# A change to a kernel

A Trainium2 kernel in Tile. Each change is traced through the code before it is run; then its result is given, and at the end why.

## The inputs

From the reference program:

~~~python
D_MODEL = 1024
BATCH = 1
SEQ = 1024
DEPTH = 2
N_MIXERS = 2
N_ATTN_LAYERS = (DEPTH + 1) // 2
N_HGRN_LAYERS = DEPTH // 2
ATTN_HEAD_DIM = 64
ATTN_HEADS = D_MODEL // ATTN_HEAD_DIM
DILATED_PATTERNS = ((128, 1), (512, 4), (2048, 16))
N_GROUPS = len(DILATED_PATTERNS)
ROPE_THETA = 10000.0
HGRN_EXPAND = 128
HGRN_HEADS = D_MODEL // HGRN_EXPAND
HGRN_DK = HGRN_EXPAND
HGRN_DV = D_MODEL // HGRN_HEADS
HGRN_CHUNK = 64
D_FF = 4 * D_MODEL
LN_EPS = 1e-5
RMS_EPS = 1e-6
DEEPNORM_ALPHA = (2 * DEPTH) ** 0.25
DEEPNORM_BETA = (8 * DEPTH) ** -0.25
kernel_name = 'hybrid_dilated_attn_hgrn2_deepnorm'
F32 = jnp.float32
_drawn_inputs = setup_inputs
def setup_inputs(seed: int = 0) -> dict:
    key = jax.random.key(seed)
    ks = jax.random.split(key, 13)
    d_attn_in = N_GROUPS * 3 * ATTN_HEADS * ATTN_HEAD_DIM
    d_attn_out = ATTN_HEADS * ATTN_HEAD_DIM
    d_hgrn_in = 2 * HGRN_HEADS * HGRN_DK + HGRN_HEADS * HGRN_DV
    d_hgrn_out = HGRN_HEADS * HGRN_DV
    nrm = lambda k, shape, scale: jax.random.normal(k, shape, F32) * scale
    return {
        'x': nrm(ks[0], (BATCH, SEQ, D_MODEL), 1.0),
        'attn_w_in': nrm(ks[1], (N_ATTN_LAYERS, D_MODEL, d_attn_in), D_MODEL ** -0.5),
        'attn_w_out': nrm(ks[2], (N_ATTN_LAYERS, d_attn_out, D_MODEL), d_attn_out ** -0.5 * DEEPNORM_BETA),
        'hgrn_w_in': nrm(ks[3], (N_HGRN_LAYERS, D_MODEL, d_hgrn_in), D_MODEL ** -0.5),
        'hgrn_w_out': nrm(ks[4], (N_HGRN_LAYERS, d_hgrn_out, D_MODEL), d_hgrn_out ** -0.5 * DEEPNORM_BETA),
        'hgrn_norm_g': 1.0 + nrm(ks[5], (N_HGRN_LAYERS, d_hgrn_out), 0.02),
        'lb_logits': nrm(ks[6], (DEPTH, HGRN_HEADS * HGRN_DK), 0.1),
        'ln_mix_g': 1.0 + nrm(ks[7], (DEPTH, D_MODEL), 0.02),
        'ln_mix_b': nrm(ks[8], (DEPTH, D_MODEL), 0.02),
        'ln_ffn_g': 1.0 + nrm(ks[9], (DEPTH, D_MODEL), 0.02),
        'ln_ffn_b': nrm(ks[10], (DEPTH, D_MODEL), 0.02),
        'ffn_w_up': nrm(ks[11], (DEPTH, D_MODEL, D_FF), D_MODEL ** -0.5),
        'ffn_w_down': nrm(ks[12], (DEPTH, D_FF, D_MODEL), D_FF ** -0.5 * DEEPNORM_BETA),
    }
def setup_inputs(seed=0):
    import zlib
    import numpy as np
    out = dict(_drawn_inputs(seed))
    spreads = {}
    factors = {'hgrn_norm_g': 60.239, 'lb_logits': 8.0}
    for name, (base, spread) in spreads.items():
        noise = np.random.default_rng([zlib.crc32(name.encode()), seed]).standard_normal(out[name].shape)
        drawn = base * np.exp(spread * noise) if base else spread * noise
        out[name] = __import__('jax').numpy.asarray(drawn.astype(out[name].dtype))
    for name, factor in factors.items():
        out[name] = (out[name] * factor).astype(out[name].dtype)
    return out
~~~

## The kernel

This version passes the check below. Parts that the changes do not touch are left out, as marked.

~~~python
import math
from contextlib import ExitStack
import concourse.bass as bass
import concourse.tile as tile
from concourse import mybir
from concourse.masks import make_identity
from concourse._compat import with_exitstack
F32 = mybir.dt.float32
F32R = mybir.dt.float32r
U8 = mybir.dt.uint8
AF = mybir.ActivationFunctionType
ALU = mybir.AluOpType
AX = mybir.AxisListType
P = 128
D = 1024
S = 1024
# ... lines 17 to 27 left out
CH = 64
CL = 64
NCH = S // CH
# ... lines 31 to 33 left out
SPILL = (6, 5)
NKA = (6, 6)
EARLY = (2, 0)
NAHEAD = 8
# ... lines 38 to 42 left out
HOLD = 5
LOADDN = 8
SPLITDN = 2
SPLIT3 = 4
SHIFT = 4
AHEADDN = 4
LOADW = 8
# ... lines 50 to 59 stand in the diff
VISITS = {(2, 1): ((3, 8), (11, 14), (15, 18)), (0, 2): ((3, 6), (8, 11), (13, 18)),
          (1, 0): ((3, 6), (8, 11), (12, 15), (17, 20))}
VISITS_END = {(2, 1): ((3, 7), (10, 13), (14, 17)), (0, 2): ((5, 8), (9, 12), (13, 18)),
              (1, 0): ((6, 9), (11, 14), (15, 17), (18, 20))}
ROPE = {(2, 1): (((-5, -3, -2, -1), (4, 7, 7, 8)), ((-2, 0, 1, 2), (5, 8, 9, 9))),
        (0, 2): (((-5, -3, -2, -1), (4, 7, 8, 8)), ((-2, 0, 1, 2), (5, 10, 11, 11))),
        (1, 0): (((-5, -3, -2, -1), (4, 8, 8, 8)), ((-2, 0, 1, 2), (5, 10, 11, 11)))}
ROPE_END = {(0, 2): (((-3, -1, 0, 0), (3, 4, 5, 5)), ((-1, 1, 2, 3), (4, 7, 8, 9))),
# ... lines 68 to 98 left out
):
    nc = tc.nc
    cp = ctx.enter_context(tc.tile_pool(name="cp", bufs=1))
    up = ctx.enter_context(tc.tile_pool(name="up", bufs=NSLOT))
    wp = ctx.enter_context(tc.tile_pool(name="wp", bufs=4))
    sp = ctx.enter_context(tc.tile_pool(name="sp", bufs=4))
    ps = ctx.enter_context(tc.tile_pool(name="ps", bufs=1, space=bass.MemoryType.PSUM))
    dp = ctx.enter_context(tc.tile_pool(name="dp", bufs=1, space=bass.MemoryType.DRAM))
    def U(name, dt=F32):
        return up.tile([P, 1024], dt, name=name, tag="u")
    mm_next = [0]
    def bank(tag, name):
        if tag == "mm":
            tag = f"mm{mm_next[0] % 3}"
            mm_next[0] += 1
        return ps.tile([P, 512], F32, name=name, tag=tag, bufs={"s": 2, "pt": 2}.get(tag, 1))
    def small(shape, name, bufs=4, dt=F32):
        return sp.tile(shape, dt, name=name, tag=name, bufs=bufs)
    act = nc.scalar.activation
    class in_order:
        def __init__(self, engines, loose=()):
            self.engines, self.loose = engines, loose
        def __enter__(self):
            self.first = len(nc.cur_bb.bb.instructions)
        def __exit__(self, *_):
            before = {}
            for i in list(nc.cur_bb.bb.instructions)[self.first:]:
                if i.engine in self.engines and i.name not in self.loose:
                    if i.engine in before:
                        tc.add_manual_dep(i, before[i.engine], mybir.DependencyInfo(
                            mybir.DependencyClass.NoSync, mybir.DependencyReason.DATA), reason="in_order")
                    before[i.engine] = i.name
            self.last = before
    def behind(f, names):
        def g():
            first = len(nc.cur_bb.bb.instructions)
# ... lines 135 to 141 left out
    ident = cp.tile([P, P], F32, name="ident")
# ... lines 143 to 147 left out
    one = cp.tile([P, 1], F32, name="one")
    nc.gpsimd.memset(one, 1.0)
    def split(raw, hi, lo):
        act(hi, raw, AF.Copy)
        nc.vector.tensor_sub(lo, raw, hi.bitcast(F32))
    def w_load(ap, name):
        raw = U(name + "r")
        nc.sync.dma_start(raw, ap)
        hi = U(name + "h", F32R)
        lo = U(name + "l", F32R)
        split(raw, hi, lo)
        return hi, lo
    class XT:
        def __init__(self, name):
            self.hi = [U(name + "h", F32R) for _ in range(NK // 2)]
            self.lo = [U(name + "l", F32R) for _ in range(NK // 2)]
# ... lines 164 to 191 left out
    def ln_math(z, gB, bB, store=None):
        st = small([P, 2, 6], "lnst")
# ... lines 194 to 214 left out
    def z_tr(z, tags=("pt", "pt")):
        out_ = []
        for j in range(2):
            pt = bank(tags[j], "lnpt")
# ... lines 219 to 223 left out
    def put(his, los, src, c, eng=None):
        src = src.rearrange("p (k c) -> p k c", c=P)
        for i in range(2):
            hi = his[i].rearrange("p (k c) -> p k c", c=512)[:, :, c]
            lo = los[i].rearrange("p (k c) -> p k c", c=512)[:, :, c]
# ... lines 229 to 233 left out
        for j, pt in enumerate(z_tr(z, ("pt", "s"))):
            put(x_.hi[2 * j:2 * j + 2], x_.lo[2 * j:2 * j + 2], pt, c)
    class Fast:
        def __init__(self, name):
            self.name, self.parts, self.raw, self.seen = name, {}, {}, []
# ... lines 239 to 251 left out
        def add(self, t, z):
            half, c = t // 4, slice((t % 4) * P, (t % 4) * P + P)
            first = not self.seen or self.seen[0] == half
# ... lines 255 to 257 left out
            def scratch(n):
                return wp.tile([P, 512], F32, name=f"fs{n}", tag="p" if n % 2 else "pts")
# ... lines 260 to 295 left out
    def attention(pre):
# ... lines 297 to 307 left out
        ORDERS = ((2, 1, 6, 7, 4, 5, 3), (3, 5, 1, 6, 7, 4, 2))
        seq = [(gi, i, j) for gi in range(len(groups)) for i in ORDERS[gi % 2] for j in range(len(groups[gi]))]
        begin_of = [min(n for n, q in enumerate(seq) if q[0] == gi) for gi in range(len(groups))] + [len(seq)]
        L, R = slice(0, 512), slice(512, 1024)
# ... lines 312 to 334 left out
        def split_x(i, src):
            hi = [U("xh", F32R) for _ in range(2)]
            lo = [U("xl", F32R) for _ in range(2)]
# ... lines 338 to 378 left out
        raw, H = {}, {}
        def load_w(n):
            if n >= len(seq):
                return
            gi, i, j = seq[n]
            if gi == 0 and i in (2, 1):
                c = R if i == 2 else L
                if i == 2:
                    raw[gi, j, 0] = U("wa")
                nc.sync.dma_start(raw[gi, j, 0][:, c], w_attn[pairs[gi][j][0]][:, c])
                return
            for half in {1: (0,), 2: (0,), 6: (0, 1), 7: (0, 1), 3: (0, 1), 5: (1,), 4: (1,)}[i]:
                if (gi, j, half) not in raw:
                    raw[gi, j, half] = U("w" + "ab"[half])
                    nc.sync.dma_start(raw[gi, j, half], w_attn[pairs[gi][j][half]])
# ... lines 394 to 428 left out
        def sums_ahead(n):
            for k in (n, n + 2):
                if back_first(k):
                    gi, _, j = seq[k]
# ... lines 433 to 461 left out
        class Inner:
            def __init__(self, u, hold):
                self.pr, self.g = units[u]
                self.u, self.hold = u, hold
                self.chunks = [tuple(range(8))] if self.g == 2 else [(0, 1, 2, 3), (4, 5, 6, 7)]
                self.at_, self.p, self.pt, self.s = {}, {}, {}, {}
                self.sS = small([P, 2, 2, 8], "stats", 4)
# ... lines 469 to 562 left out
            def pv(self, c):
# ... lines 564 to 582 left out
                for b in self.chunks[c]:
# ... lines 584 to 587 left out
                    for i in range(nb):
                        kb = b - nb + 1 + i
# ... lines 590 to 602 left out
            def stats(self):
                pt = bank("o", "mpt")
# ... lines 605 to 679 left out
        oN = []
        fill = {}
        def at(slot, f, first=False):
            fill.setdefault(slot, []).insert(0 if first else len(fill.get(slot, [])), f)
        ep, acc, part = {}, {}, {}
# ... lines 685 to 690 left out
        def product(n):
            gi, i, j = seq[n]
            back = gi % 2
            begin, end = (i in (3, 5, 1, 2), i in (3, 5, 4, 2)) if back else (i in (2, 1, 5), i in (2, 4, 3))
# ... lines 695 to 697 left out
            hi, lo = opT[m_of(n)]
# ... lines 699 to 705 left out
            kind, u = groups[gi][j]
# ... lines 707 to 782 left out
        pend = []
# ... lines 784 to 812 left out
        for gi, items in enumerate(groups):
# ... lines 814 to 817 left out
            kind = tuple(units[u][1] for u in us)
            todo = [(u, c) for u in us for c in range(1 if units[u][1] == 2 else 2)]
# ... lines 820 to 866 left out
        order = in_order((mybir.EngineType.PE, mybir.EngineType.DVE, mybir.EngineType.Activation), loose)
# ... lines 868 to 870 left out
        first = load_x("21")
        next(first)
        load_w(0)
        for _ in first:
# ... lines 875 to 934 left out
        DVE, POOL = mybir.EngineType.DVE, mybir.EngineType.Pool
        end = {DVE: order.last[DVE]}
# ... lines 937 to 939 left out
        mine = [[lambda: w[0]().vtrans(0, "pt")], [lambda: w[0]().vtrans(1, "pt")], [lambda: w[0]().pv(0), lambda: w[1]().vtrans(0, "pt")],
# ... lines 941 to 943 left out
                [lambda: w[2]().pv(1), lambda: muls[p6][NMIX + 4]()], [lambda: w[3]().vtrans(0, "pt"), lambda: muls[p6][NMIX + 5]()],
                [lambda: w[3]().vtrans(1, "pt"), lambda: tails[p6]()],
                [lambda: w[3]().pv(0)], [lambda: w[3]().pv(1)]]
        last = [[lambda k=k: muls[p7][k]()] for k in range(NMIX, NMIX + 6)]
        last.append([lambda: tails[p7]()])
        lists = [done[k:k + 1] + (mine[k] if k < len(mine) else []) for k in range(max(len(done), len(mine)))] + last
        return oN, lists, {DVE: last_low[0]}
    class Out:
        def __init__(self, w_dram, name, mixer):
            self.w_dram, self.name, self.mixer = w_dram, name, mixer
            self.w, self.raw, self.xo = {}, {}, [None, None]
        def load_w(self, k):
            raw = U("wor")
            self.w[k] = (U("woh", F32R), U("wol", F32R), raw)
            self.split_w(k, 0)
        def pre_steps(self, oN):
            for k in range(PREA):
                self.load(k, oN, 0)
                raw = U("wor")
                self.w[k] = (None, None, raw)
                nc.sync.dma_start(raw[:, :512], self.w_dram[k][:, :512])
            def steps():
                for k in range(PREA):
                    raw = self.w[k][2]
                    hi, lo = U("woh", F32R), U("wol", F32R)
                    self.w[k] = hi, lo, raw
                    split(raw[:, :512], hi[:, :512], lo[:, :512])
# ... lines 971 to 974 left out
        def split_w(self, k, dm):
            hi, lo, raw = self.w[k]
            c = slice(dm * 512, dm * 512 + 512)
            nc.sync.dma_start(raw[:, c], self.w_dram[k][:, c])
            split(raw[:, c], hi[:, c], lo[:, c])
            if dm == 1:
                self.w[k] = (hi, lo)
        def load(self, k, oN, h):
            if k >= SPILL[self.mixer]:
                self.raw[k] = oN[k]
                return
            self.raw[k] = U("onr")
            c = slice(h * 512, h * 512 + 512)
            nc.sync.dma_start(self.raw[k][:, c], oN[k][:, c])
        def split_k(self, k, h):
# ... lines 990 to 998 stand in the diff
        w = pr.w
        xo = pr.xo
        name = pr.name
        split_k = pr.split_k
        for k in range(NK):
            a[k] = (lambda t, k=k: xo[t // 4].h(k, slice((t % 4) * P, (t % 4) * P + P)),
                    lambda t, k=k: xo[t // 4].l(k, slice((t % 4) * P, (t % 4) * P + P)))
        nka = NKA[pr.mixer]
        def operands():
            for k in range((PREA, NPRE)[pr.mixer], nka):
                pr.load(k, oN, 0)
                pr.load_w(k)
# ... lines 1011 to 1015 left out
        def load_z(t):
            while len(z) <= min(t, 7):
                zt = U("z")
                nc.sync.dma_start(zt, resid(len(z)))
                z.append(zt)
        load_z(2)
        parts = {}
        total = max(len(fill), 1)
        count = [0, 0]
        ticks = 3 * nka + 5 * 7
        def tick():
            count[0] += 1
            while fill and count[1] * ticks < count[0] * total:
                for f in fill.pop(0):
                    f()
                count[1] += 1
        def stage_a(tiles, ks):
            os = [bank("mm", "pmm") for _ in tiles]
            for k in ks:
                for (t, dm), o in zip(tiles, os):
                    rows(o, a, w, t, dm, (k,), k == ks[0], k == ks[-1])
                    tick()
            for (t, dm), o in zip(tiles, os):
                c = slice(dm * 512, dm * 512 + 512)
                nc.vector.scalar_tensor_tensor(z[t][:, c], z[t][:, c], ALPHA, o, op0=ALU.mult, op1=ALU.add)
# ... lines 1041 to 1113 left out
    def ffn(li, xf, late, res, gB_ap, bB_ap, last, pre=None, mid=None, side=None):
        hd = hds[li]
        SRC = ("A11", "A12", "S4", "A22", "S1", "S2", "S3")
        NB = ("11", "21", "22", "T4", "T1", "T2", "T3")
        NP = NFF // 2
        v = nc.vector
        L, R = slice(0, 512), slice(512, 1024)
        seq = [(p, i) for p in range(NAHEAD) for i in (1, 2)]
        seq += [(p, i) for p in range(NAHEAD) for i in (6, 5, 7, 4, 3)]
        seq += [(p, i) for p in range(NAHEAD, NP) for i in (1, 6, 2, 7, 5, 4, 3)]
        raw, comb, H = {}, {}, {}
        st = [{} for _ in range(NP)]
        def key(p, half, i):
# ... lines 1127 to 1191 left out
        def product_up(n):
            p, i = seq[n]
            o, w, b = acc(p, i), H.pop((p, i)), NB[i - 1]
            begin, end = i in (1, 6, 5, 4), i in (2, 7, 4, 3)
# ... lines 1196 to 1217 left out
                    v.tensor_add(c22, st[p]["C"], u3)
# ... lines 1219 to 1280 left out
        def split_down(n):
# ... lines 1282 to 1285 left out
            first = len(nc.cur_bb.bb.instructions)
# ... lines 1287 to 1322 left out
        def product_down(n):
# ... lines 1324 to 1330 left out
            begin, end = j == 0 and i in (1, 5, 6, 2), j == NP - 1 and i in (1, 2, 3, 4)
# ... lines 1332 to 1338 left out
        z, sb, norm, todo = {}, {}, {}, []
# ... lines 1340 to 1360 left out
        def after(n):
# ... lines 1362 to 1370 left out
            if j == NP - 1:
# ... lines 1372 to 1391 left out
                elif i == 2:
# ... lines 1393 to 1398 left out
                    else:
                        todo.extend([None] * 17)
                elif qs == PASS[0]:
                    for q in qs:
                        plus(q, R, x_[q])
                    if last:
                        todo.extend([None, lambda: norm_of(0), None, None, None, None, lambda: norm_of(1), None])
                    else:
                        todo.extend([None, lambda: tr(6), None, lambda: norm_of(0), None, None, None,
                                     lambda: tr(7), None, lambda: norm_of(1), None, None, None])
                elif qs == PASS[1]:
                    plus(qs[0], R, x_[qs[0]])
                    todo.extend([None, lambda: norm_of(2)])
                    if pre:
                        todo.append(pre)
                else:
                    plus(qs[0], R, x_[qs[0]])
                    while todo:
                        f = todo.pop(0)
# ... lines 1418 to 1420 left out
            elif todo:
                f = todo.pop(0)
# ... lines 1423 to 1425 left out
        def beside(rate):
            credit[0] += rate if side else 0
            while credit[0] >= 1:
                credit[0] -= 1
                next(side, None)
# ... lines 1431 to 1436 left out
        order = in_order((mybir.EngineType.PE, mybir.EngineType.DVE, mybir.EngineType.SP, ))
        for n in range(len(seq)):
            if n == 2 * NAHEAD:
                order.__enter__()
            load_up(n + LOADUP)
            if n + AHEADDN >= len(seq):
                split_down(n + AHEADDN - len(seq))
# ... lines 1444 to 1450 stand in the diff
            while done < (n + SPLITAH if n + SPLITAH < 2 * NAHEAD else max(n + SPLITUP, 2 * NAHEAD - 1)) + 1:
                split_up(done)
                done += 1
            if n + LOADDN >= len(seq):
                load_down(n + LOADDN - len(seq))
        low_up()
        order.__exit__()
        order = in_order((mybir.EngineType.DVE,))
        order.__enter__()
        for n in range(len(steps)):
            if n == NP:
                order.__exit__()
            if mid and n >= 3 * NP:
                next(mid, None)
# ... lines 1465 to 1468 left out
            beside(SIDE_DOWN.get(steps[n][0], 0))
# ... lines 1470 to 1474 left out
    def hgrn_consts(hc):
        lg = cp.tile([P, 2, 8], F32, name="lg")
        before = [i.name for i in nc.cur_bb.bb.instructions if i.engine == mybir.EngineType.SP][-1]
# ... lines 1478 to 1491 left out
        act(e, e, AF.Exp)
# ... lines 1493 to 1506 left out
        def safe_ln(src, name):
            t = c8(name)
            v.tensor_scalar(t, src, 1e-18, None, op0=ALU.max)
            act(t, t, AF.Ln)
            return t
        def cut(t, src, name):
# ... lines 1513 to 1516 left out
            v.tensor_scalar(m, m, -1.0, 1e30, op0=ALU.add, op1=ALU.mult)
            v.tensor_add(t, t, m)
        lbm = c8("lbm")
        v.tensor_scalar(lbm, lb, 1e-18, None, op0=ALU.max)
        yield
        C = safe_ln(oml, "C")
        yield
        dd = c8("dd")
        v.tensor_scalar(dd, oml, -1.0, 1.0, op0=ALU.mult, op1=ALU.add)
# ... lines 1526 to 1532 left out
        v.tensor_mul(C, C, dd)
        v.tensor_mul(iz, iz, lb)
        v.tensor_sub(C, C, iz)
        yield
        yield from cut(C, oml, "Cm")
# ... lines 1538 to 1540 left out
        cm = cp.tile([P, 512], U8, name="cm")
        cmf = wp.tile([P, 512], F32, name="cmf", tag="p")
        nc.sync.dma_start(cmf, cmask)
        v.tensor_copy(cm, cmf)
        hc.extend((lbm, C, g, cm))
    class Gates:
        FORM = {5: 0, 6: 1, 7: 2, 3: 3}
        def __init__(self):
            self.d = dp.tile([12, 4, P, 1024], F32, name="gwd")
            v = [[("v", i, k) for k in range(4)] for i in (1, 2, 6, 7, 5, 4, 3)]
            self.seq = v[0] + [("g", 0, 2), ("g", 1, 2)] + v[1]
            self.seq += [("g", h, i) for h, i in ((0, 1), (2, 2), (0, 5), (0, 6), (0, 3), (0, 7))]
# ... lines 1553 to 1560 stand in the diff
        def sums(self):
            L, R = slice(0, 512), slice(512, 1024)
            v = nc.vector
            todo = [("g", 0)] + [("v", k) for k in range(4)] + [("g", h) for h in range(1, 8)]
            def load(kind, k):
                a, b = U("pa"), U("pb")
                if kind == "g":
                    nc.sync.dma_start(a, w_hgrn[8 + k])
                    nc.sync.dma_start(b, w_hgrn[k])
                    return a[:, L], a[:, R], b[:, L], b[:, R]
                nc.sync.dma_start(a, w_hgrn_i[k])
                nc.sync.dma_start(b, w_hgrn_i[k + 4])
                return a[:, L], b[:, L], a[:, R], b[:, R]
            nxt = load(*todo[0])
            yield
            stores = []
            for n, (kind, k) in enumerate(todo):
                u = k + 8 * (kind == "v")
                a11, a12, a21, a22 = nxt
                ta, tb = U("ps"), U("ps")
                sums = ta[:, L], ta[:, R], tb[:, L], tb[:, R]
                H = []
                def hi(i):
                    H.append(U("pH", F32R))
                    act(H[i][:, L], sums[i], AF.Copy)
                def lo(i):
                    v.tensor_sub(H[i][:, R], sums[i], H[i][:, L].bitcast(F32))
                    stores.append((self.d[u, i], H[i]))
                def store():
                    while stores:
                        dst, src = stores.pop(0)
                        nc.gpsimd.dma_start(dst, src.bitcast(F32))
                v.tensor_add(sums[0], a21, a22)
                hi(0)
                store()
                yield
                v.tensor_sub(sums[1], sums[0], a11)
# ... lines 1598 to 1611 stand in the diff
                hi(3)
                yield
                lo(2)
                yield
                store()
                lo(3)
                yield
# ... lines 1619 to 1625 stand in the diff
            if i in self.FORM:
                t = self.H[e] = U("H", F32R)
                nc.sync.dma_start(t.bitcast(F32), self.d[unit, self.FORM[i]])
                return
            t = self.raw[e] = wp.tile([P, 512], F32, name="wr", tag="p")
            c = slice(0, 512) if i == 1 or i == 2 and kind == "v" else slice(512, 1024)
            if kind == "v":
                src = w_hgrn_i[b + 4 * (i > 1)]
            else:
                src = w_hgrn[a + 8 * (i < 4)]
            nc.sync.dma_start(t, src[:, c])
        def split(self, n):
            if n >= len(self.seq) or self.seq[n] not in self.raw:
                return
            e = self.seq[n]
            raw = self.raw.pop(e)
            t = self.H[e] = U("H", F32R)
            split(raw, t[:, 0:512], t[:, 512:1024])
        def begin(self):
            for n in range(4):
                self.load(n)
            for n in range(4):
                self.split(n)
    def hgrn(xf, late, consts, pre, gw):
        lbm, C, gT, cm = consts
        NB = ("11", "21", "22", "T4", "T1", "T2", "T3")
        L, R = slice(0, 512), slice(512, 1024)
        both = U("aT")
        aT = both[:, 0:512]
        nc.gpsimd.memset(aT, 0.0)
        sm = both[:, 512:1024]
# ... lines 1657 to 1761 stand in the diff
                part[n, q // 2] = U("v" + n)
            return part[n, q // 2][:, (q % 2) * 512:(q % 2) * 512 + 512]
        def keep_values(t, c, src):
            nc.sync.dma_start(vald[t][:, c], src)
        def values(i, k):
            H, b = gw.H.pop(("v", i, k)), NB[i - 1]
            if k == 0 and i in (1, 5):
                cur["x"] = [bank(t, "pvx") for t in ("mm0", "mm1", "mm2", "o")]
            if k == 0 and i == 6:
                cur["y"] = [bank(t, "pvy") for t in ("s", "s", "pt", "pt")]
            o = cur["x" if i in (1, 2, 5, 3) else "y"]
            begin, end = k == 0 and i in (1, 5, 6), k == 3 and i in (2, 3, 4)
            for q in range(4):
                c = slice(q * P, (q + 1) * P)
                xh, xl = xf.h(b, k)[:, c], xf.l(b, k)[:, c]
                nc.tensor.matmul(o[q], xh, H[:, L], start=begin, stop=False, skip_group_check=True)
                nc.tensor.matmul(o[q], xh, H[:, R], start=False, stop=False, skip_group_check=True)
                nc.tensor.matmul(o[q], xl, H[:, L], start=False, stop=end, skip_group_check=True)
            if k < 3:
                return
            for q in range(4):
                if i == 1:
                    act(piece("p1", q), o[q], AF.Copy)
                elif i == 2:
                    act(piece("c11", q), o[q], AF.Copy)
                    keep_values(4 + q, L, piece("c11", q))
                elif i == 6:
                    v.tensor_add(piece("u2", q), o[q], piece("p1", q))
                elif i == 7:
                    v.tensor_add(piece("u3", q), o[q], piece("p1", q))
                elif i == 5:
                    v.tensor_add(piece("u3", q), o[q], piece("u3", q))
                    keep_values(q, R, piece("u3", q))
                elif i == 4:
                    v.tensor_add(piece("p1", q), o[q], piece("p1", q))
                    keep_values(4 + q, R, piece("p1", q))
                else:
# ... lines 1799 to 1805 stand in the diff
                z_[h] = U("ze")
            elif i == 1:
                o = gb[h] = bank(f"mm{h % 3}", "pg")
            elif i == 5:
                o = gc[h] = bank(f"mm{(h + 1) % 3}", "pg")
                q_[h] = U("qe")
            else:
                o = gc[h] if i == 3 else gb[h]
            H, b = gw.H.pop(("g", h, i)), NB[i - 1]
            begin, end = i in (2, 1, 5), i in (2, 3, 4)
            for k in range(4):
                wh, wl = H[:, k * P:(k + 1) * P], H[:, 512 + k * P:512 + (k + 1) * P]
                nc.tensor.matmul(o, wh, xf.h(b, k), start=begin and k == 0, stop=False, skip_group_check=True)
                nc.tensor.matmul(o, wh, xf.l(b, k), start=False, stop=False, skip_group_check=True)
                nc.tensor.matmul(o, wl, xf.h(b, k), start=False, stop=end and k == 3, skip_group_check=True)
            if i == 2:
                act(z_[h][:, R], o, AF.Copy)
            elif i == 1:
                v.tensor_add(z_[h][:, R], o, z_[h][:, R])
            elif i == 5:
                act(q_[h][:, L], o, AF.Copy)
            elif i == 6:
                act(z_[h][:, L], o, AF.Copy)
            elif i == 3:
                v.tensor_add(z_[h][:, L], o, z_[h][:, L])
            elif i == 7:
# ... lines 1832 to 1899 stand in the diff
    x1d = dp.tile([S, D], F32, name="x1d")
    x3d = dp.tile([S, D], F32, name="x3d")
    x5d = dp.tile([S, D], F32, name="x5d")
    pr = Out(w_attn_out, "a", 0)
    oN, fill, low = attention(pr.pre_steps)
    xf, late = outproj_ln(pr, oN, fill, lambda t: x[t * P:(t + 1) * P, :],
                          ln_mix_g[0], ln_mix_b[0], x1d, low)
    hc = []
    gw = Gates()
    xf, late = ffn(0, xf, late, x1d, ln_ffn_g[0], ln_ffn_b[0], False, gw.begin, hgrn_consts(hc), gw.side)
    pr = Out(w_hgrn_out, "h", 1)
    oN, fill = hgrn(xf, late, hc, pr.pre, gw)
    xf, late = outproj_ln(pr, oN, fill, lambda t: x3d[t * P:(t + 1) * P, :],
                          ln_mix_g[1], ln_mix_b[1], x5d)
    ffn(1, xf, late, x5d, ln_ffn_g[1], ln_ffn_b[1], True)
def _constants():
# ... lines 1916 to 1919 left out
    ang = inv[:, None] * np.arange(S, dtype=f)[None, :]
# ... lines 1921 to 1930 left out
    cm = (kj[:, :CH] >= qi % CH).astype(f)
    cmask = np.tile(cm, (1, 8))
    sm = np.ones((P, S), f)
    sm[:, ::CH] = 0.0
    return {"cos_t": cos_t, "sin_t": sin_t, "masks": masks, "cmask": cmask, "smask": sm}
# ... lines 1936 to 1977 left out
~~~

## The check

Each version is built for the chip and then run in the instruction-level simulator with its race detector on. The run must end, and the outputs must be finite and agree with the reference within bounds. A version can fail by a data race, a semaphore race, a deadlock, NaN or inf, wrong values, a read of memory that it has not written, or a refusal by the build. The simulator fills memory that was never written with NaN and refuses most reads of bytes that still belong to an earlier tile. Tile gives a tile its slot at its first write; tiles of one tag take their slots in the order in which the code first writes them, while other ready work may be reordered; a deadlock over slots is found when the kernel is built.

## Change 1, to the kernel above

~~~diff
--- before.py
+++ after.py
@@ -50,10 +50,8 @@
 SPLITW = 5
 KEEP = (7, 9, 12, 16, 19)
 REREAD = {32: 2}
-PREH = (5, 3, 4)
 AHEADH = 4
-SPLITH = 2
-SIDE_UP = {(0, 5): 2, (1, 2): 2, (1, 7): 1, (1, 5): 2, (2, 2): 2, (2, 7): 1, (2, 5): 2}
+SIDE_UP = {(1, 2): 2, (1, 7): 1, (1, 5): 2, (2, 2): 2, (2, 7): 1, (2, 5): 2}
 SIDE_DOWN = {5: 0.9, 4: 0.25, 2: 0.25}
 STAYS = 1
 NMIX = 7
@@ -990,9 +988,17 @@
             if self.xo[h] is None:
                 self.xo[h] = new_xT(h, self.name + "o")
             split(self.raw[k][:, h * 512:(h + 1) * 512], self.xo[h].h(k), self.xo[h].l(k))
-        def pre(self, oN, k):
-            self.load(k, oN, 0)
-            self.load_w(k)
+        def pre(self, oN, k, step):
+            if step == 0:
+                self.load(k, oN, 0)
+                raw = U("wor")
+                self.w[k] = (None, None, raw)
+                nc.sync.dma_start(raw[:, :512], self.w_dram[k][:, :512])
+                return
+            raw = self.w[k][2]
+            hi, lo = U("woh", F32R), U("wol", F32R)
+            self.w[k] = hi, lo, raw
+            split(raw[:, :512], hi[:, :512], lo[:, :512])
             self.split_k(k, 0)
     def outproj_ln(pr, oN, fill, resid, gB_ap, bB_ap, keep, low=None):
         a = {}
@@ -1444,7 +1450,7 @@
             product_up(n)
             low_up()
             sum_up(1)
-            beside(SIDE_UP.get(((n - 2 * NAHEAD) // 40, seq[n][1]), 0) if 2 * NAHEAD + 10 <= n < len(seq) - 4 else 0)
+            beside(SIDE_UP.get(((n - 2 * NAHEAD) // 40, seq[n][1]), 0) if 2 * NAHEAD + 40 <= n < len(seq) - 4 else 0)
             f = late.pop(0) if late else None
             if f:
                 f()
@@ -1553,8 +1559,7 @@
             self.seq += v[2] + [("g", 0, 4)] + v[3] + v[4] + v[5] + v[6]
             for h in range(1, 8):
                 self.seq += [("g", h, i) for i in (1, 5, 6, 3, 7)]
-                if h + 2 < 8:
-                    self.seq.append(("g", h + 2, 2))
+                self.seq.append(("g", h + 2, 2) if h + 2 < 8 else None)
                 self.seq.append(("g", h, 4))
             self.raw, self.H = {}, {}
             self.side = self.sums()
@@ -1598,14 +1603,14 @@
                 hi(1)
                 yield
                 lo(0)
+                if n + 1 < len(todo):
+                    nxt = load(*todo[n + 1])
                 yield
                 store()
                 v.tensor_sub(sums[2], a11, a21)
                 hi(2)
                 yield
                 lo(1)
-                if n + 1 < len(todo):
-                    nxt = load(*todo[n + 1])
                 yield
                 store()
                 v.tensor_sub(sums[3], a12, sums[1])
@@ -1619,7 +1624,7 @@
             store()
             yield
         def load(self, n):
-            if n >= len(self.seq) or self.seq[n] in self.raw or self.seq[n] in self.H:
+            if n >= len(self.seq) or self.seq[n] is None or self.seq[n] in self.raw or self.seq[n] in self.H:
                 return
             e = kind, a, b = self.seq[n]
             i, unit = (a, 8 + b) if kind == "v" else (b, a)
@@ -1657,105 +1662,138 @@
         nc.sync.dma_start(sm, smask[:, 0:512])
         v = nc.vector
         vald = dp.tile([8, P, 1024], F32, name="vald")
-        vn = {}
-        def head_pieces(hd, kd, kd2, qd, dec, oNt):
-            st = {}
-            def val(t):
-                return vn[hd][:, t * P:(t + 1) * P]
-            def trans():
-                d = U("k2n")
+        class Head:
+            def __init__(self, hd):
+                self.hd = hd
+            def val(self, t):
+                return self.vn[:, t * P:(t + 1) * P]
+            def forget0(self):
+                self.z = z_.pop(self.hd)
+                a1 = self.a1 = U("a1")
+                act(a1, self.z, AF.Abs)
+                act(a1, a1, AF.Exp, scale=-1.0)
+                act(a1, a1, AF.Ln, bias=one)
+            def forget1(self):
+                ls = self.ls = U("ls")
+                z, a1, hd = self.z, self.a1, self.hd
+                v.scalar_tensor_tensor(ls, z, 0.0, a1, op0=ALU.min, op1=ALU.subtract)
+                v.scalar_tensor_tensor(z, z, 0.0, a1, op0=ALU.max, op1=ALU.add)
+                act(ls, ls, AF.Exp, bias=C[:, hd:hd + 1])
+                act(ls, ls, AF.Ln, bias=lbm[:, hd:hd + 1])
+            def forget2(self):
+                for c in (L, R):
+                    v.tensor_tensor_scan(self.a1[:, c], sm, self.ls[:, c], 0.0, op0=ALU.mult, op1=ALU.add)
+                v.tensor_add(self.z, self.z, self.a1)
+            def forget3(self):
+                z, hd = self.z, self.hd
+                bl = self.a1.rearrange("p (c i) -> p c i", i=CH)[:, :, CH - 1:CH]
+                act(self.ls, z, AF.Exp, bias=C[:, hd:hd + 1], scale=-1.0)
+                dec = self.dec = small([P, NCH], "dec", 3)
+                act(dec, bl.rearrange("p c i -> p (c i)"), AF.Exp)
+                zv = z.rearrange("p (c i) -> p c i", i=CH)
+                v.tensor_tensor(zv, bl.broadcast_to([P, NCH, CH]), zv, op=ALU.subtract)
+            def query0(self):
+                self.q = q_.pop(self.hd)
+                self.a3 = U("a3")
+                act(self.a3, self.q, AF.Abs)
+            def forget4(self):
+                act(self.z, self.z, AF.Exp, bias=C[:, self.hd:self.hd + 1])
+            def query1(self):
+                a3 = self.a3
+                act(a3, a3, AF.Exp, scale=-1.0)
+                act(a3, a3, AF.Ln, bias=one)
+                v.scalar_tensor_tensor(a3, self.q, 0.0, a3, op0=ALU.min, op1=ALU.subtract)
+                v.tensor_add(a3, a3, self.a1)
+            def query2(self):
+                act(self.a3, self.a3, AF.Exp)
+                v.tensor_mul(self.q, self.q, self.a3)
+            def trans(self):
+                d = self.k2n = U("k2n")
                 for j in range(2):
                     pt = bank("pt", "hpt")
                     for i in range(4):
                         b = j * 4 + i
-                        nc.tensor.transpose(pt[:, i * P:(i + 1) * P], kd2[:, b * P:(b + 1) * P], ident)
+                        nc.tensor.transpose(pt[:, i * P:(i + 1) * P], self.z[:, b * P:(b + 1) * P], ident)
                     act(d[:, j * 512:(j + 1) * 512], pt, AF.Copy)
-                st["k2n"] = d
-            def amat():
-                a = bank("s", "as")
+            def amat(self):
+                a = self.am = bank("o", "as")
                 for c in range(NCH):
                     w = slice(c * CH, (c + 1) * CH)
-                    nc.tensor.matmul(a[c % 2 * CH:c % 2 * CH + CH, c // 2 * CH:(c // 2 + 1) * CH], kd[:, w], qd[:, w],
-                                     start=True, stop=True, skip_group_check=True)
-                v.copy_predicated(aT, cm, a)
-            def kv(j):
-                if j == 0:
-                    st["S"] = [U("stA"), U("stB")]
-                kb = [bank("s" if j else "pt", "kvps") for _ in range(2)]
-                cs = [c for c in range(j * 8, j * 8 + 8) if c < NCH - 1]
-                for c in cs:
-                    r = slice((c % 2) * CH, (c % 2) * CH + CH)
-                    t = c // 2
-                    nc.tensor.matmul(kb[c % 2][:, (t % 4) * P:(t % 4 + 1) * P], st["k2n"][r, t * P:(t + 1) * P],
-                                     val(t)[r], start=True, stop=True, skip_group_check=True)
-                for c in cs:
-                    dst = state(c + 1)
-                    kvc = kb[c % 2][:, (c // 2 % 4) * P:(c // 2 % 4 + 1) * P]
+                    nc.tensor.matmul(a[c % 2 * CH:c % 2 * CH + CH, c // 2 * CH:(c // 2 + 1) * CH], self.ls[:, w],
+                                     self.q[:, w], start=True, stop=True, skip_group_check=True)
+            def masked(self):
+                v.copy_predicated(aT, cm, self.am)
+            def kv(self):
+                self.S = [U("stA"), U("stB")]
+                self.kb = {}
+                for j in range(2):
+                    kb = self.kb[j] = [bank("s" if j else "pt", "kvps") for _ in range(2)]
+                    for c in range(j * 8, min(j * 8 + 8, NCH - 1)):
+                        r = slice((c % 2) * CH, (c % 2) * CH + CH)
+                        t = c // 2
+                        nc.tensor.matmul(kb[c % 2][:, (t % 4) * P:(t % 4 + 1) * P], self.k2n[r, t * P:(t + 1) * P],
+                                         self.val(t)[r], start=True, stop=True, skip_group_check=True)
+            def states(self, j):
+                for c in range(j * 8, min(j * 8 + 8, NCH - 1)):
+                    dst = self.state(c + 1)
+                    kvc = self.kb[j][c % 2][:, (c // 2 % 4) * P:(c // 2 % 4 + 1) * P]
                     if c == 0:
                         v.tensor_copy(dst, kvc)
                     else:
-                        v.scalar_tensor_tensor(dst, state(c), dec[:, c:c + 1], kvc, op0=ALU.mult, op1=ALU.add)
-            def state(c):
-                return st["S"][c // 8][:, (c % 8) * P:(c % 8 + 1) * P]
-            def omats():
-                os = [bank("o", "ho"), bank("s", "ho")]
+                        v.scalar_tensor_tensor(dst, self.state(c), self.dec[:, c:c + 1], kvc, op0=ALU.mult, op1=ALU.add)
+            def state(self, c):
+                return self.S[c // 8][:, (c % 8) * P:(c % 8 + 1) * P]
+            def omats(self):
+                os = self.os = [bank("o", "ho"), bank("s", "ho")]
                 def part(c):
                     h = c // 2 % 2 * CH
                     return os[c % 2][h:h + CH, c // 4 * P:(c // 4 + 1) * P]
                 for c in range(NCH):
                     r = slice(c % 2 * CH, c % 2 * CH + CH)
-                    nc.tensor.matmul(part(c), aT[r, c // 2 * CH:(c // 2 + 1) * CH], val(c // 2)[r],
+                    nc.tensor.matmul(part(c), aT[r, c // 2 * CH:(c // 2 + 1) * CH], self.val(c // 2)[r],
                                      start=c < 4, stop=False, skip_group_check=True)
                 for c in (b + i for b in range(0, NCH, 4) for i in (0, 2, 1, 3)):
                     if c:
-                        nc.tensor.matmul(part(c), qd[:, c * CH:(c + 1) * CH], state(c), start=False, stop=c > 11,
-                                         skip_group_check=True)
-                onorm(os)
-                del vn[hd]
-            def onorm(os):
-                w = small([P, 4, 8], "rms")
+                        nc.tensor.matmul(part(c), self.q[:, c * CH:(c + 1) * CH], self.state(c), start=False,
+                                         stop=c > 11, skip_group_check=True)
+            def squares(self):
+                w = self.w = small([P, 4, 8], "rms")
                 sq = wp.tile([P, 512], F32, name="sq", tag="p")
-                for j, o in enumerate(os):
+                for j, o in enumerate(self.os):
                     for e in range(4):
                         c = slice(e * P, (e + 1) * P)
                         act(sq[:, c], o[:, c], AF.Square, accum_out=w[:, 0, j * 4 + e:j * 4 + e + 1])
                 v.tensor_scalar(w[:, 0], w[:, 0], 1.0 / P, RMS_EPS, op0=ALU.mult, op1=ALU.add)
                 act(w[:, 1], w[:, 0], AF.Ln)
                 act(w[:, 1], w[:, 1], AF.Exp, scale=-0.5)
+            def scaled(self):
+                w = self.w
                 v.tensor_mul(w[:, 2], w[:, 0], w[:, 1])
                 v.tensor_mul(w[:, 2], w[:, 2], w[:, 1])
                 v.tensor_scalar(w[:, 2], w[:, 2], -0.5, 1.5, op0=ALU.mult, op1=ALU.add)
                 v.tensor_mul(w[:, 3], w[:, 2], w[:, 1])
-                for j, o in enumerate(os):
+                self.on = []
+                for j, o in enumerate(self.os):
                     on = wp.tile([P, 512], F32, name="on", tag="pts")
                     v.tensor_mul(on.rearrange("p (t e) -> p t e", e=P), o.rearrange("p (t e) -> p t e", e=P),
                                  w[:, 3, j * 4:j * 4 + 4].unsqueeze(2).broadcast_to([P, 4, P]))
-                    st["on", j] = on
-            def otr(j):
-                on = st.pop(("on", j))
-                pt = bank("pt", "opt")
-                for i in range(4):
-                    nc.tensor.transpose(pt[:, i * P:(i + 1) * P], on[:, i * P:(i + 1) * P], ident)
-                act(oNt.rearrange("p (s h j e) -> p j s h e", h=2, j=2, e=CH)[:, j],
-                    pt.rearrange("p (s h e) -> p s h e", h=2, e=CH), AF.Identity, scale=gT[:, hd:hd + 1])
-                if j == 1:
-                    if hd < SPILL[1]:
-                        nc.sync.dma_start(ond[1, hd], oNt)
-                    oN.append(ond[1, hd] if hd < SPILL[1] else oNt)
-            return [
-                [lambda: load_values(hd), trans],
-                [lambda: kv(0), lambda: kv(1)],
-                [amat],
-                [],
-                [omats],
-                [],
-                [],
-                [lambda: otr(0), lambda: otr(1)],
-            ]
-        def load_values(hd):
-            vn[hd] = U("vn")
-            nc.sync.dma_start(vn[hd].rearrange("p (t c) -> p t c", c=P),
-                              vald[:, :, hd * P:(hd + 1) * P].rearrange("t p c -> p t c"))
+                    self.on.append(on)
+            def outs(self):
+                hd = self.hd
+                oNt = U("oN")
+                for j, on in enumerate(self.on):
+                    pt = bank("s" if j else "o", "opt")
+                    for i in range(4):
+                        nc.tensor.transpose(pt[:, i * P:(i + 1) * P], on[:, i * P:(i + 1) * P], ident)
+                    act(oNt.rearrange("p (s h j e) -> p j s h e", h=2, j=2, e=CH)[:, j],
+                        pt.rearrange("p (s h e) -> p s h e", h=2, e=CH), AF.Identity, scale=gT[:, hd:hd + 1])
+                if hd < SPILL[1]:
+                    nc.sync.dma_start(ond[1, hd], oNt)
+                oN.append(ond[1, hd] if hd < SPILL[1] else oNt)
+            def values(self):
+                self.vn = U("vn")
+                nc.sync.dma_start(self.vn.rearrange("p (t c) -> p t c", c=P),
+                                  vald[:, :, self.hd * P:(self.hd + 1) * P].rearrange("t p c -> p t c"))
         part, cur = {}, {}
         def piece(n, q):
             if (n, q // 2) not in part:
@@ -1799,7 +1837,6 @@
                     v.tensor_add(piece("u2", q), o[q], piece("u2", q))
                     keep_values(q, L, piece("u2", q))
         z_, q_, gb, gc = {}, {}, {}, {}
-        heads = {}
         def gate(h, i):
             if i == 2:
                 o = bank("s" if h < 2 else f"mm{h % 3}", "pg")
@@ -1832,68 +1869,65 @@
                 v.tensor_add(q_[h][:, L], o, q_[h][:, L])
             else:
                 act(q_[h][:, R], o, AF.Copy)
-        def forget(hd):
-            z = z_.pop(hd)
-            a1 = U("a1")
-            act(a1, z, AF.Abs)
-            act(a1, a1, AF.Exp, scale=-1.0)
-            act(a1, a1, AF.Ln, bias=one)
-            ls = U("ls")
-            v.scalar_tensor_tensor(ls, z, 0.0, a1, op0=ALU.min, op1=ALU.subtract)
-            v.scalar_tensor_tensor(z, z, 0.0, a1, op0=ALU.max, op1=ALU.add)
-            act(ls, ls, AF.Exp, bias=C[:, hd:hd + 1])
-            act(ls, ls, AF.Ln, bias=lbm[:, hd:hd + 1])
-            b = a1.rearrange("p (c i) -> p c i", i=CH)
-            for c in (L, R):
-                v.tensor_tensor_scan(a1[:, c], sm, ls[:, c], 0.0, op0=ALU.mult, op1=ALU.add)
-            bl = b[:, :, CH - 1:CH]
-            v.tensor_add(z, z, a1)
-            act(ls, z, AF.Exp, bias=C[:, hd:hd + 1], scale=-1.0)
-            zv = z.rearrange("p (c i) -> p c i", i=CH)
-            v.tensor_tensor(zv, bl.broadcast_to([P, NCH, CH]), zv, op=ALU.subtract)
-            act(z, z, AF.Exp, bias=C[:, hd:hd + 1])
-            dec = small([P, NCH], "dec", 3)
-            act(dec, bl.rearrange("p c i -> p (c i)"), AF.Exp)
-            heads[hd] = dict(kd=ls, kd2=z, dec=dec, b=a1)
-        def query(hd):
-            q, e = q_.pop(hd), heads[hd]
-            a3 = U("a3")
-            act(a3, q, AF.Abs)
-            act(a3, a3, AF.Exp, scale=-1.0)
-            act(a3, a3, AF.Ln, bias=one)
-            v.scalar_tensor_tensor(a3, q, 0.0, a3, op0=ALU.min, op1=ALU.subtract)
-            v.tensor_add(a3, a3, e.pop("b"))
-            act(a3, a3, AF.Exp)
-            v.tensor_mul(q, q, a3)
-            e["qd"] = q
         oN = []
-        pend = []
+        fill = {}
+        first = {h: gw.seq.index(("g", h, 1)) for h in range(1, 8)}
+        first[0] = first[1] - 7
+        def at(n, f):
+            fill.setdefault(n, []).append(f)
+        for h in range(8):
+            w = Head(h)
+            s0 = first[h]
+            g, q = (gw.seq.index(("g", 0, 3)), gw.seq.index(("g", 0, 4))) if h == 0 else (s0 + 3, s0 + 6)
+            for n, f in enumerate((w.forget0, w.forget1, w.forget2, w.forget3)):
+                at(g + n, f)
+            at(q, w.query0)
+            at(g + 3, w.forget4)
+            at(q + 1, w.query1)
+            at(s0 + 7, w.values)
+            at(s0 + 8, w.trans)
+            at(q + 2, w.query2)
+            at(s0 + 9, w.kv)
+            at(s0 + 9, lambda w=w: w.states(0))
+            at(s0 + 10, lambda w=w: w.states(1))
+            at(s0 + 10, w.amat)
+            at(s0 + 11, w.masked)
+            at(s0 + 12, w.omats)
+            at(s0 + 13, w.squares)
+            at(s0 + 14, w.scaled)
+            at(s0 + 15, w.outs)
+        rank = {"scaled": 0, "outs": 2}
+        order = in_order((mybir.EngineType.PE, mybir.EngineType.DVE, mybir.EngineType.Activation))
+        order.__enter__()
         for n, e in enumerate(gw.seq):
-            kind, a, b = e
             gw.load(n + AHEADH)
-            gw.split(n + SPLITH)
-            if kind == "v":
-                values(a, b)
-            else:
-                if a == 7 and b in PREH:
-                    pre(oN, PREH.index(b))
-                gate(a, b)
-            if n > 15:
-                next(gw.side, None)
+            for k in range(n + 1, n + 6):
+                if k < len(gw.seq) and gw.seq[k] and gw.seq[k][0] == "g" and gw.seq[k][2] in (1, 2, 4):
+                    gw.load(k + 2)
+            if e and e[0] == "v":
+                values(*e[1:])
+            elif e:
+                gate(*e[1:])
             if late and n % 2 == 0:
                 late.pop(0)()
-            if kind == "g" and a > 0 and n > 38 and pend:
-                for f in pend.pop(0):
-                    f()
-            if kind == "g" and b == 3:
-                forget(a)
-            if kind == "g" and b == 4:
-                query(a)
-                oNt = U("oN")
-                new = head_pieces(a, heads[a]["kd"], heads[a]["kd2"], heads[a]["qd"], heads[a]["dec"], oNt)
-                pend = [(pend[i] if i < len(pend) else []) + (new[i] if i < len(new) else [])
-                        for i in range(max(len(pend), len(new)))]
-        return oN, pend
+            for f in sorted(fill.pop(n, []), key=lambda f: rank.get(f.__name__, 1)):
+                f()
+            for d in range(2, 6):
+                if n + d < len(gw.seq) and gw.seq[n + d] and gw.seq[n + d][0] == "v" and d == 2:
+                    gw.split(n + d)
+                elif n + d < len(gw.seq) and gw.seq[n + d] and gw.seq[n + d][0] == "g" and (
+                        d == {1: 5, 2: 4, 4: 5}.get(gw.seq[n + d][2]) or d == 2):
+                    gw.split(n + d)
+            if 15 < n < first[1] or n % 7 in (first[1] % 7 + 2, first[1] % 7 - 5, first[1] % 7 + 6, first[1] % 7 - 1):
+                next(gw.side, None)
+            k = n - first[7]
+            if 0 <= k < 3:
+                pre(oN, k, 0)
+            if 3 <= k + 0 < 6:
+                pre(oN, k - 3, 1)
+        order.__exit__()
+        end = [fill[n] for n in sorted(fill)]
+        return oN, end
     ond = dp.tile([2, NK, P, S], F32, name="ond")
     hds = [dp.tile([7, NFF // 2, P, 512], F32, name=f"hd{i}") for i in range(2)]
     p1d = dp.tile([2, NAHEAD, P, 512], F32, name="p1d")
~~~

### Trace

1. Hunks in order.
- Constants: `PREH` and `SPLITH` are removed, and `SIDE_UP` loses `(0, 5): 2`.
- `Out.pre` is split into two steps. It touches tag `u` tiles `onr`, `wor`, `woh`, `wol`, and the `xo` tiles.
- `beside` in the up phase now starts at `2 * NAHEAD + 40`.
- `Gates.seq` gets `None` for the absent gate of heads 6 and 7.
- In `sums`, the next load moves from after `lo(1)` to after `lo(0)`.
- `Gates.load` skips `None`.
- `head_pieces`, `forget` and `query` become class `Head`. `amat` moves from bank `s` to `o`, and the output transposes move from `pt` to `o` and `s`.
- The main loop uses `fill` indexed by position, PE/DVE/Activation order edges, new gate loads and splits, and a thinner `next(gw.side, None)`.

2. Positions in `gw.seq`.
- v[0] is 0–3, and g(0,2), g(1,2) are 4 and 5.
- v[1] is 6–9. Then come (0,1), (2,2), (0,5), (0,6), (0,3), (0,7) at 10–15.
- v[2] is 16–19, (0,4) is 20, and v[3] to v[6] are 21–36.
- Head h ≥ 1 starts at 37+7(h-1), with i = 1, 5, 6, 3, 7, (h+2,2) or None, 4.
- `first[7]` is 79, the length is 86, and `first[0]` is 30.

3. Does any part of a head read an attribute before it is set?
- For h ≥ 1, `forget0` to `forget3` run at s0+3 to s0+6.
- At s0+6 the inserted order is forget3, query0, forget4. The ranks are equal and `sorted` is stable, so the scaled and shifted `z` is ready before its last Exp.
- query1 and `values` run at s0+7, `trans` and query2 at s0+8, kv and states(0) at s0+9, states(1) and amat at s0+10. Then follow masked, omats, squares, scaled and outs at s0+11 to s0+15.
- Head 0 has g=14 and q=20, so query2 is at 22 and `values` at 37. The last value product is at 36, so all `keep_values` stores precede that load in code.
- The lambdas bind `w=w`, and the other entries are bound methods with a `__name__`. This question closes.

4. PSUM banks over one period.
- `trans` takes both `pt` banks at s0+8 and copies them out. kv at s0+9 takes `pt` for j=0 and `s` for j=1.
- The preceding head's outs falls at this head's s0+8. `rank` puts outs after trans, but outs uses `o` and `s`, not `pt`.
- kv therefore takes `s` after outs has been read by its act. amat takes the one `o` bank at s0+10, masked reads it at s0+11, and omats takes it again at s0+12.
- The `s` banks of kv are read by states(1) at s0+10. scaled at s0+14 reads both `os` before outs at s0+15 reallocates `o`. No later tile waits on a later-coded reader.

5. Accumulation bits in `omats`.
- Chunks 0–3 use `start=True` on (os0, rows 0–63), (os1, rows 0–63), (os0, rows 64–127), (os1, rows 64–127). Each pair of quadrants is cleared once per bank, which matches the Trainium skill's PSUM page on zero regions.
- Chunks 4–15 find clear bits and overwrite. The state products then add. In `amat` every product is a single start/stop write to its own columns.
- `aT` was zeroed once. masked writes it at s0+11 and the next head's at s0+18, while omats reads at s0+12. This is closed.

6. Is every gate operand present when popped?
- `load(n + 4)` covers all n ≥ 4. `split` with d=2 is a fallback for every v and g entry.
- For (0,1) at 10, the d=5 try at n=5 finds no raw. The load comes at n=6 and the split at n=8.
- (7,1) at 79 has a `None` at 77, so its load comes at n=75 and its split at n=77.
- `None` is guarded in load, in the lookahead and in the splits.
- A `wr` tile shares tag `p` (wp's default is 4 bufs) with `sq`. About two raws are live at a time, so that tag holds.

7. `pre`.
- At n=79–81, step 0 loads k=0,1,2 from `ond`, because k < `SPILL[1]` = 5. Head 2's outs runs at 44+15 = 59, so `oN[k]` exists.
- Step 1 at n=82–84 builds `woh` and `wol` and leaves `(hi, lo, raw)`, the same form that `load_w` leaves for `split_w(k, 1)`.

8. Is `self.d` stored before it is loaded?
- `sums` makes one initial yield, 8 per item for 12 items, and a last one: 98 calls. Item m's slots 0–3 are stored at calls 5+8m, 7+8m, 9+8m, 10+8m. Head 7 is m=11: 93, 95, 97, 98.
- Up phase: n ≥ 56 and n < 108. Group 1 holds six each of i = 2, 7, 5, giving 30. Group 2 gives 5+2 = 7. The total is 37; formerly it was 49.
- In hgrn, `n % 7` can match only 4 and 1. That gives 1, 4, 8, 11, 15, then 16–36, so 26 calls through n=36. Next come 39, 43, 46, 50, 53, 57, 60, 64, 67, 71, 74, so 37 calls through n=77.
- (7,3) at 82 is loaded at n=78, because seq[80] has i=5 and gives no earlier lookahead. It needs all 98 calls done, so the down phase must supply at least 98-37-37 = 24.
- The definition of `steps` is left out. If i = 5, 4 and 2 each had exactly 16 steps, the rates would give 14.4+4+4, or 22, which is two short. More passes of any of them would satisfy it. This stays open.

9. The other units against the same count.
- Head 6 (m=10) needs 85 for slot 0 at n=66. Calls through n=65 are 37+26+8 = 71 plus the down count, so 14 suffices.
- (7,5) loads at n=73 and needs 93, and (7,6) loads at n=74 and needs 95. Calls through 72 and 73 are 37+36 = 73, so 20 and 22 suffice.
- (7,7) loads at n=79 and needs 97. Calls through n=78 are 75, so 22 suffices. Only (7,3) needs 24.

10. The moved `nxt = load(...)`.
- a11, a12, a21, a22 were unpacked at the item's start, so rebinding `nxt` does not disturb them. The cost is two more `u` tiles held for two more calls. `NSLOT` is left out, so no slot total can be formed.

11. Order edges.
- They follow code order on PE, DVE and Activation, and the data dependences in steps 3 to 7 also run forward in code. No cycle arises from them alone.

12. Weighing.
- Head scheduling, banks and operands close. The riskiest new access is the DRAM load of `self.d[11, 3]` at n=78. A miscount there would be a read of unwritten memory. Its margin depends on the down-phase count, which no printed line settles.
- Slot pressure ranks second and also has no total. No printed line establishes a failure, so the forecast leans to a pass, with real doubt kept for that load.

Verdict before the run: it passes the check (chance of passing: 57 in 100).

### Result

The version deadlocked.

~~~text
DeadlockException: Deadlock detected!
Tile fs1_16288 (needed by I-16295, InstTensorTensor from kernel.py::275) is waiting for a slot of tag 'p' of pool 'wp' (bufs=4); all of that tag's slots are held by fs3_16290, wr_16248, wr_16250, wr_16252.
Tile lnpt_16372 (needed by I-16373, InstMatmult from kernel.py::219) is waiting for a slot of tag 'pt' of pool 'ps' (bufs=2); all of that tag's slots are held by lnpt_16275, lnpt_16367.
If the tiles on a line above must be live at the same time, raise bufs= for their tag or give some of them another tag.
  line 2008, in kernel: with _tile.TileContext(nc) as tc:
~~~

## Trying a fix

The first line says that `fs1_16288`, scratch of the late transforms, finds the four `p` slots held by its sibling `fs3_16290` and three `wr` tiles. At n=0 of the `hgrn` loop, `gw.load(n + AHEADH)` loads position 4, and the added lookahead, seeing gates at 4 and 5, loads value entries 6 and 7: three raws. `late.pop(0)()` runs next, before `gw.split`; 4 is split later that turn, 6 and 7 at n=4 and 5. The new DVE and Activation edges forbid those splits to pass the late work, closing the cycle. `lnpt_16372` waiting on `pt` likely follows. Dropping the lookahead alone would fail at n=4, with 6, 7 and 8 live before the split. At most two raws may be live beside two scratches, so late work belongs after the turn's splits.

~~~diff
--- before.py
+++ after.py
@@ -1909,6 +1909,4 @@
             elif e:
                 gate(*e[1:])
-            if late and n % 2 == 0:
-                late.pop(0)()
             for f in sorted(fill.pop(n, []), key=lambda f: rank.get(f.__name__, 1)):
                 f()
@@ -1919,4 +1917,6 @@
                         d == {1: 5, 2: 4, 4: 5}.get(gw.seq[n + d][2]) or d == 2):
                     gw.split(n + d)
+            if late and n % 2 == 0:
+                late.pop(0)()
             if 15 < n < first[1] or n % 7 in (first[1] % 7 + 2, first[1] % 7 - 5, first[1] % 7 + 6, first[1] % 7 - 1):
                 next(gw.side, None)
~~~

After the turn's splits, the raws live at late work are 6 and 7 at n=0 and 2, 7 and 8 at n=4, 9 and 10 at n=6, and none at n=8. With two scratches that fills four slots exactly. The late work still stands between the same products. A third `p` scratch in the left-out lines would break the count. The `u` slots and the open count for `self.d[11, 3]` could also hide a second fault. Chance of passing: 66 in 100.

The patched version produced NaN or inf.

~~~text
NonfiniteError: gwd_10587 has 131072 nan elements, 100%
~~~

### A second try, on top of the first

The first fault is gone: the version builds, and one that it hid now shows. The 131072 NaN elements of `gwd_10587` are one 128 by 1024 block of `self.d`, read before its store. Trace step 8's open count fits, though head 7 is unit 7, so the block is likely `self.d[7, 3]`. Slot 3 of the twelfth item needs call 98, and (7,3) at position 82 is loaded at n=78. The cut `SIDE_UP` and later start give 37 up-phase calls; the thinned `next(gw.side, None)` gives 37 through n=77. Sixteen down steps each for products 5, 4 and 2 likely add 22, making 96. At least two more calls must come before n=78. Calling every turn from n=72 gives five more, when the item likely needs no further `u` tile.

~~~diff
--- before.py
+++ after.py
@@ -1919,5 +1919,5 @@
             if late and n % 2 == 0:
                 late.pop(0)()
-            if 15 < n < first[1] or n % 7 in (first[1] % 7 + 2, first[1] % 7 - 5, first[1] % 7 + 6, first[1] % 7 - 1):
+            if 15 < n < first[1] or n > first[7] - 8 or n % 7 in (first[1] % 7 + 2, first[1] % 7 - 5, first[1] % 7 + 6, first[1] % 7 - 1):
                 next(gw.side, None)
             k = n - first[7]
~~~

With 22 down-phase calls, n=71 makes call 95 and n=74 now makes call 98, four turns before (7,3) is loaded. The loads at n=73 and 74 need 93 and 95 and have 96 and 97. No u tile is newly taken by calls 96 to 98, so slot pressure should not rise. A down phase under 20 calls would still starve (7,6), and values computed after this read remain untested. Chance of passing: 80 in 100.

The patched version passed the check.

The pass confirms that the patched code builds and that the gate reads find stored data; it was not run on a chip. Both faults are cured. Late work now follows the turn's fills and splits, and n=72 to 77 lose part of the thinner side schedule. The two-scratch limit and 22 down-phase calls were guesses at left-out lines. The terms `first[1] % 7 - 5` and `first[1] % 7 + 6` are -3 and 8, which `n % 7` never equals; reduced modulo 7 they are 4 and 1, which the other two terms already give, so they neither add nor lose a call.

## Why change 1 failed

Two rules decide the case. By the check's text, a tile gets its slot at its first write. That a slot is freed only after its tile's last reader is inferred, and it fits the held slots. With `in_order` edges, that reader must not stand later in the ordered stream than the write that waits. The original kernel loaded only entry 4 at n=0, called `gw.split` before `late`, and had no such edges.

The second rule is for the DRAM tile. A load coded before the store of its block has no earlier write to wait for, so it reads unwritten bytes. Only the number of `next` calls made before the load puts that store first. The original had no `None` entries, so (7,3) stood at position 81 and was loaded at n=77. It had 49 calls in the up phase and one on every turn after n=15, so 61 from n=16 to 76. That is 110 before that load without any down-phase call, against the 98 needed.

On a chip. The build stops while the instructions are being ordered, so no program exists and nothing reaches a chip.

The trace in hindsight. Step 6 went wrong. It says "About two raws are live at a time, so that tag holds", counting only `wr` and `sq`. Listing the loads at n=0 shows three raws live. The late callbacks inherited from `ffn` were left out, although `scratch` prints `tag="p" if n % 2 else "pts"` and `late.pop(0)()` stands between the loads and the splits.

Step 11 then said "No cycle arises from them alone", which left the slots out. It looked at data dependences running forward in code, but not at a slot whose release lies later in the ordered Activation and DVE streams than the write that needs it.

Step 8 counted the calls well and had the shortfall in hand: its supposed case of 22 down-phase calls is two short of the 24 that it found needed. The NaN run fits that case, but the verdict still leaned to a pass. Step 12 named the block `self.d[11, 3]`. For a gate, `i, unit = (a, 8 + b) if kind == "v" else (b, a)` makes the unit the head, so the block is `self.d[7, 3]`; 11 is the item's place in `todo`.

Step 5 is also loose where it gives each `amat` product its own columns: products 2j and 2j+1 write the same columns on different partitions, in different quadrants, which does no harm.

To carry over. When a change adds prefetch loads and puts the consuming engines under order edges, count for each tag the tiles live at every trip, the first ones too, including the scratch of callbacks run between load and split, and check that no needed release comes later in the ordered stream. When a change thins the calls of a generator that stores to DRAM, count the calls made before each load, and treat a count that comes out short in the likeliest case as a failure.
